# A change to a kernel

A Trainium2 kernel in raw Bass. Each change is traced through the code before it is run; then its result is given, and at the end why.

## The inputs

From the reference program:

~~~python
D_MODEL = 1024
BATCH = 1
SEQ = 512
DEPTH = 2
GROUP_WIDTH = 256
MIX_WIDTH = 4 * GROUP_WIDTH
Q_BLOCK = 128
EPS = 1e-6
D_FF = 2816
A_HEADS = 4
A_HEAD_DIM = 64
IDX_HEADS = 8
IDX_DIM = 32
TOPK_MAX = 256
REL_BUCKETS = 32
REL_MAX_DIST = 128
B_HEADS = 4
B_KEY_DIM = 32
B_VAL_DIM = 64
B_GATE_RANK = 16
B_GATE_TAU = 16.0
B_CHUNK = 64
C_CHANNELS = 256
C_KERNEL = 31
D_HEADS = 4
D_Q_RANK = 256
D_KV_RANK = 128
D_NOPE = 64
D_ROPE = 32
D_V = 64
D_QK = D_NOPE + D_ROPE
ROPE_THETA = 10000.0
IN_WIDTHS = (
    A_HEADS * A_HEAD_DIM, A_HEADS * A_HEAD_DIM, A_HEADS * A_HEAD_DIM,
    IDX_HEADS * IDX_DIM, IDX_DIM, IDX_HEADS,
    B_HEADS * B_KEY_DIM, B_HEADS * B_KEY_DIM, B_HEADS * B_VAL_DIM,
    B_GATE_RANK, B_HEADS * B_VAL_DIM,
    2 * C_CHANNELS,
    D_Q_RANK, D_KV_RANK, D_ROPE,
)
IN_WIDTH = sum(IN_WIDTHS)
N_EVEN = (DEPTH + 1) // 2
N_ODD = DEPTH // 2
HEAD_DIM = 64
ATT_HEADS = D_MODEL // (2 * HEAD_DIM)
ATT_WIDTH = ATT_HEADS * HEAD_DIM
ATT_BLOCK = 128
def setup_inputs(seed=0):
    out = dict(first_inputs(seed))
    for name, value in second_inputs(seed + 1).items():
        if name != "x":
            out[name + "_2"] = value
    return out
def setup_inputs(seed=0):
    import zlib
    import numpy as np
    out = dict(_drawn_inputs(seed))
    spreads = {}
    factors = {'a_q_norm': 6.361,
     'a_k_norm': 6.045,
     'd_qa_norm': 6.422,
     'd_kva_norm': 2.993,
     'd_q_norm': 6.984,
     'd_k_norm': 7.126,
     's5_a_re_2': 200.0,
     'rg_conv_b_2': 4.158,
     'rg_b_r_2': 64.0,
     'rg_b_i_2': 42.476,
     's5_a_im_2': 56.68,
     's5_log_dt_2': 60.368,
     's5_b_re_2': 64.0,
     's5_b_im_2': 64.0,
     's5_c_re_2': 64.0,
     's5_c_im_2': 64.0}
    for name, (base, spread) in spreads.items():
        noise = np.random.default_rng([zlib.crc32(name.encode()), seed]).standard_normal(out[name].shape)
        drawn = base * np.exp(spread * noise) if base else spread * noise
        out[name] = __import__('jax').numpy.asarray(drawn.astype(out[name].dtype))
    for name, factor in factors.items():
        out[name] = (out[name] * factor).astype(out[name].dtype)
    return out
~~~

## The kernel

This version passes the check below. Parts that the changes do not touch are left out, as marked.

~~~python
import math
from itertools import count
import numpy as np
import concourse.bass as bass
from concourse import mybir
from contextlib import ExitStack
F32 = mybir.dt.float32
F32R = mybir.dt.float32r
I32 = mybir.dt.int32
ALU = mybir.AluOpType
ACT = mybir.ActivationFunctionType
AX = mybir.AxisListType
P = 128
SEQ = 512
TB = SEQ // P
D = 1024
KD = D // P
# ... lines 18 to 24 left out
A_HEADS, A_DIM = 4, 64
# ... lines 26 to 31 left out
E_HEADS, E_DIM, E_ROPE = 8, 64, 16
# ... lines 33 to 127 left out
def row_starts(rows):
    out, at = {}, 0
# ... lines 130 to 175 left out
for _b, (_n, _c) in enumerate(E_BLOCKS):
    for _c in range(2):
        E_SEQ.append(("z", _b, _c, _n, 2 * (_b % 2) + _c))
        E_SEQ += E_AFTER.get(2 * _b + _c, [])
E_Z = [t for t in E_SEQ if t[0] == "z"]
# ... lines 181 to 188 stand in the diff
class Stage:
    def __init__(self, before, loads, result, ffn):
        self.loads, self.result, self.is_ffn = loads, result, ffn
        self.units, self.splits, self.results, self.ffns, self.slots = before
    def after(self):
        n = len(self.loads)
        return (self.units + n, self.splits + 1, self.results + self.result, self.ffns + self.is_ffn,
                [self.slots[q] + sum(l for m, l in enumerate(self.loads) if self.slot(m) == q) for q in range(SLOTS)])
# ... lines 197 to 203 left out
STAGES, _before = {}, (0, 0, 0, 0, [0] * SLOTS)
# ... lines 205 to 208 left out
    STAGES[_n] = Stage(_before, _loads, _n[0] != "in", _ffn)
# ... lines 210 to 236 left out
    def by(self, layer, k):
        return self.start + layer * self.per + k
# ... lines 239 to 241 left out
def program(nc, I, out):
    ctx = ExitStack()
    with ctx:
        at = {}
# ... lines 246 to 250 left out
        def sem(name, per=0, start=0):
            return Sem(ctx.enter_context(nc.semaphore(name)), per, start)
# ... lines 253 to 258 left out
        bias = sb("bias", [P, A_HEADS, SEQ])
# ... lines 260 to 271 left out
        arena = sb("arena", [P, 46, SEQ])
# ... lines 273 to 278 left out
        xn_lo = over("xn_lo", [P, KD, SEQ], "xn")
        xn_hi = over("xn_hi", [P, KD, SEQ], "hpad")
# ... lines 281 to 287 left out
        def C(name):
            a, w = CONST_COLS[name]
            if a >= CONST_W - PRO_W:
                a -= CONST_W - PRO_W
                return arena[:, 12:14, :].rearrange("p t c -> p (t c)")[:, a:a + w]
            return cst[:, a:a + w]
        def T(n):
            return arena[:, n, :]
        def W(n):
            return scratch[:, n, :]
        ident = C("ident")
# ... lines 299 to 305 left out
        t_dcq, t_dckv, t_kpe, t_dv, t_dq, t_dk = [19, 20], 21, 22, 23, [25, 26, 27, 28], [29, 30, 31, 32]
# ... lines 307 to 310 left out
        t_hraw, t_hsq, t_hr, t_hn = [0, 1], [2, 36], [37, 39], [40, 41]
        t_ab, t_qe, t_kdt, t_um = 23, 44, 42, 9
        t_o, t_osq, t_or = [10, 20], [39, 41], [2, 36]
        t_bm = [0, 1, 40]
# ... lines 315 to 320 left out
        k_gain, k_rot = b_mn[64:96, :], b_la[64:96, :]
# ... lines 322 to 341 left out
        s5_x = arena[:, 2:10, :].rearrange("p a (g m) -> p (a g) m", m=P)
        s5_xt = scratch[:, 9:11, :].rearrange("p a (g s c) -> p (a g) s c", s=S5_L, c=SSM_C)
        s5_qm = scratch[:, 0:8, :].rearrange("p a (g m) -> p (a g) m", m=P)
        s5_qt = arena[:, 10:12, :].rearrange("p a (g s c) -> p (a g) s c", s=S5_L, c=SSM_C)
        s5_tm = arena[:, 22:30, :].rearrange("p a (g m) -> p (a g) m", m=P)
        s5_wv = nc.alloc_sbuf_tensor_at("s5_wv", [P, SSM_G, P], F32, offset=at["hpad"])
        s5_u = [T(38), T(39), T(41), T(42)]
        s5_sin, s5_cos = bias[:, :, :], arena[:, 34:38, :]
        s5_vs, s5_yt = [T(18), T(19)], [T(43), T(44)]
# ... lines 351 to 356 stand in the diff
                                                                               for i in range(11)]
        ldt = sb("ldt", [96, 1])
        def power(t, at, i):
            v = T(t).rearrange("p (i g) -> p g i", g=SSM_G)[:, GQ * i:GQ * (i + 1), at:at + S5_L]
# ... lines 361 to 369 left out
        o_xc, o_r, o_i, o_gel = 9, 17, 25, 33
# ... lines 371 to 377 left out
        pro_ps = sem("pro_ps")
# ... lines 379 to 394 left out
        u_lo = sem("u_lo")
        unit_ps = sem("unit_ps")
        xn_hi_ready = sem("xn_hi_ready")
        xn_lo_ready = sem("xn_lo_ready")
# ... lines 399 to 423 left out
        mn_x = sem("mn_x", 11)
# ... lines 425 to 436 left out
        at_ps = sem("at_ps", TB)
        at_sb = sem("at_sb", 2 * TB)
# ... lines 439 to 451 left out
        dn_r = sem("dn_r", 8)
        dn_x = sem("dn_x", 8)
# ... lines 454 to 460 stand in the diff
        att_exp = sem("att_exp", 32)
# ... lines 462 to 472 left out
        tab_sin = sem("tab_sin")
# ... lines 474 to 509 left out
        oz_sb = sem("oz_sb")
        cv = sem("cv")
        og_ps = sem("og_ps")
        og_sb = sem("og_sb")
# ... lines 514 to 518 left out
        o_sqrt = sem("o_sqrt")
        o_gx = sem("o_gx")
# ... lines 521 to 527 stand in the diff
        HYB_UNITS = D_UNITS + A_UNITS
        BM = [u for u, (m, h, tb) in enumerate(HYB_UNITS) if m == "A" and tb > 0]
        block = ctx.enter_context(nc.Block())
        def sp_unit(sp, st, n, used=None):
            if used is not None and n < SLOTS:
                sp.e.wait_ge(w_used.h, used - 1 + (st.slot(n) // 2 != st.slot(0) // 2))
            elif st.units + n >= SLOTS:
# ... lines 535 to 723 left out
        def split_product(ps, slot, t, hi, lo, start, stop, M=P):
# ... lines 725 to 735 left out
        def pe_ffn(pe, st, n, order=tuple(range(KD))):
# ... lines 737 to 780 left out
            with pe.e.Fori(0, NF // SLOTS - 1) as i:
                for q in range(SLOTS):
                    pe.e.wait_ge(u_lo.h, u0 + SLOTS * i + (SLOTS + q + 1))
                    pe.e.wait_ge(h_lo_ready.h, f * NF + SLOTS * i + (SLOTS + q + 1))
                    hi, lo = [t[:, bass.ds(SLOTS * i + (SLOTS + q), 1), :].rearrange("p a c -> p (a c)") for t in (h_hi, h_lo)]
# ... lines 786 to 801 left out
        def pe_z(pe, st):
            ni = 0
            for n, t in enumerate(Z_SEQ):
# ... lines 805 to 807 left out
                if t[0] == "idx":
# ... lines 809 to 812 left out
                    N = (tb + 1) * P
# ... lines 814 to 906 left out
        def pe_mixers(pe):
# ... lines 908 to 956 left out
            pe.e.wait_ge(at_sb.h, at_sb.by(pe.l, 2 * TB))
# ... lines 958 to 975 left out
        def pe_attention(pe, units, ops):
            U = len(units)
            for i in range(U + 6):
                if i < U:
                    ops["ready"](pe, i)
                    m, h, tb = units[i]
                    if i >= 3:
                        pe.e.wait_ge(att_exp.h, att_exp.by(pe.l, i - 2))
# ... lines 984 to 994 stand in the diff
                    if u >= 2:
                        pe.e.wait_ge(att_pt.h, att_pt.by(pe.l, u - 1))
                    for b in range(units[u][2] + 1):
                        mm = nc.tensor.transpose(pb[2 + u % 2][:, b * P:(b + 1) * P],
                                                 p_buf(units, u)[:, b * P:(b + 1) * P], ident)
# ... lines 1000 to 1012 left out
                if u >= 0 and u % 8 == 7:
# ... lines 1014 to 1017 left out
                    for tb in range(TB):
                        mm = nc.tensor.transpose(pb[5][:, tb * P:(tb + 1) * P], o_buf(units, p)[:, tb * P:(tb + 1) * P], ident)
                    mm.then_inc(att_y.h, 1)
        def hyb_qk(m, h):
            if m == "D":
                return T(t_dq[h])[0:D_QK, :], T(t_dk[h])[0:D_QK, :]
            r = 64 * (h % 2)
# ... lines 1025 to 1034 stand in the diff
            return v[:, b, h * 64:(h + 1) * 64]
        def hyb_ready(eng, u):
            if u in (3, 5):
                pe_out_mean(eng, (u - 3) // 2)
            if u == 2:
                eng.e.wait_ge(o_sq.h, o_sq.by(eng.l, 1))
                eng.e.wait_ge(dn_ln.h, dn_ln.by(eng.l, 8))
                eng.e.wait_ge(mn_ln.h, mn_ln.by(eng.l, 7))
            if u == 8:
# ... lines 1044 to 1050 stand in the diff
                eng.e.wait_ge(pro_sb.h, 4 + 2 + A_HEADS)
            if u in BM:
                eng.e.wait_ge(att_bm.h, att_bm.by(eng.l, BM.index(u) + 1))
        HYB = dict(qk=hyb_qk, mask=hyb_mask, v=hyb_v, ready=hyb_ready)
        def att_free(pe, m):
            if m in (4, 5):
# ... lines 1057 to 1063 stand in the diff
            return T(e_q + h // 2)[r:r + 64, :], T(e_k + h // 2)[r:r + 64, :]
# ... lines 1065 to 1076 stand in the diff
            nz = 0
            for t in E_SEQ:
# ... lines 1079 to 1218 left out
        def _(e):
# ... lines 1220 to 1228 left out
            for k in range(KD):
# ... lines 1230 to 1234 left out
                mm.then_inc(pro_ps.h, 1)
# ... lines 1236 to 1240 left out
            for i in range(4):
                nc.tensor.transpose(pb[ROW_BANKS[i]][:, 0:P], rows[:, i, :], ident).then_inc(pro_ps.h, 1)
# ... lines 1243 to 1245 left out
            for h in range(A_HEADS):
                nc.tensor.matmul(pb[4 + h][:, :], C("flip"), arena[:, 8 + h, :], start=True, stop=True).then_inc(pro_ps.h, 1)
# ... lines 1248 to 1266 left out
            pe_out(pe, STAGES["out", "odd"], Y_ODD, lambda pe, m: None)
            pe_mean(pe, post_turn(2), 2)
            pe_ffn(pe, STAGES["ffn", "odd"], n + 3)
            pe_mean(pe, post_turn(3), 3)
            for n in range(2 * TB):
                q, tb = n // TB, n % TB
                pe.e.wait_ge(x_ready.h, X1 + 3 * KD + 4 * (q + 1))
                if n >= 4:
# ... lines 1275 to 1281 stand in the diff
            for k in range(KD):
                act.e.wait_ge(x_ready.h, n * KD + (k + 1))
                nc.scalar.activation(T(SQ + k), x[:, k, :], ACT.Square).then_inc(sq_done.h, 1)
        def act_norm(act, n, st=None):
            act_squares(act, n)
            act.e.wait_ge(norm_ps.h, turn(n) + 1)
            nc.scalar.activation(T(RT), pb[MEAN_BANK][:, :], ACT.Ln, bias=C("eps")).then_inc(norm_ln.h, 1)
            act.e.wait_ge(norm_ln.h, turn(n) + 1)
            nc.scalar.activation(T(RT), T(RT), ACT.Exp, scale=-0.5).then_inc(norm_r.h, 1)
            if st:
                for k in range(KD):
# ... lines 1293 to 1295 left out
                    nc.scalar.activation(chunk_hi(st, k), xn[:, k, :], ACT.Copy).then_inc(xn_hi_ready.h, 1)
        def act_late_norm(act, n, st, g, order=tuple(range(KD))):
            if n == 0:
                act_units(act, st, 0, 2)
            else:
                for j, k in enumerate(order):
# ... lines 1302 to 1304 left out
                    nc.scalar.activation(xn_hi[:, k, :], x[:, k, :], ACT.Identity, scale=g(k)).then_inc(xn_hi_ready.h, 1)
# ... lines 1306 to 1309 left out
            nc.scalar.activation(gain_r, pb[MEAN_BANK][:, :], ACT.Ln, bias=C("eps")).then_inc(norm_ln.h, 1)
            act.e.wait_ge(norm_ln.h, turn(n) + 1)
            nc.scalar.activation(gain_r, gain_r, ACT.Exp, scale=-0.5).then_inc(norm_r.h, 1)
            if n == 0:
                for k in range(KD):
                    nc.scalar.activation(xn_hi[:, k, :], x[:, k, :], ACT.Identity, scale=g(k)).then_inc(xn_hi_ready.h, 1)
                for h in range(A_HEADS):
                    act.e.wait_ge(pro_ps.h, KD + 4 + 2 + h + 1)
                    nc.scalar.activation(bias[:, h, :], pb[4 + h][:, :], ACT.Copy).then_inc(pro_sb.h, 1)
# ... lines 1319 to 1324 left out
        def act_ffn(act, st, then=None):
# ... lines 1326 to 1364 left out
        def act_z(act, st):
# ... lines 1366 to 1369 left out
            for n, t in enumerate(Z_SEQ):
                bank = pb[n % 4]
                if t[0] == "idx":
                    _, tb, h = t
                    N = (tb + 1) * P
# ... lines 1375 to 1383 left out
                elif t[0] == "z":
# ... lines 1385 to 1403 left out
                    for i in Z_RSTD.get(label, ()):
                        act.e.wait_ge(mn_ps.h, mn_ps.by(act.l, i + 1))
                        if i == 5:
                            act.e.wait_ge(mn_x.h, mn_x.by(act.l, 1))
                        rstd(act, pb[MEAN_BANKS[i]][:, :], T(t_zr[i]), mn_ln, mn_r, i + 1)
                else:
# ... lines 1410 to 1412 left out
                    act.e.wait_ge(mn_x.h, mn_x.by(act.l, 6))
# ... lines 1414 to 1429 left out
        def act_mixers(act):
            for i in range(8 + 1):
                if i < 8:
                    act.e.wait_ge(dh_ps.h, dh_ps.by(act.l, i + 1))
                    if i >= 2:
                        act.e.wait_ge(dn_x.h, dn_x.by(act.l, i - 1))
# ... lines 1436 to 1438 left out
                    nc.scalar.activation(T(t_hsq[i % 2])[0:w, :], pb[i % 2][0:w, :], ACT.Square).then_inc(dh_sq.h, 1)
                    nc.scalar.activation(T(t_hraw[i % 2])[0:w, :], pb[i % 2][0:w, :], ACT.Copy).then_inc(dh_sq.h, 1)
# ... lines 1441 to 1449 stand in the diff
                    act.e.wait_ge(kt_ps.h, kt_ps.by(act.l, 1))
                    nc.scalar.activation(T(t_kdt), pb[7][:, :], ACT.Copy).then_inc(kt_sb.h, 1)
                if i == 2:
                    for q in range(2):
                        act.e.wait_ge(dv_ps.h, dv_ps.by(act.l, q + 1))
                        act.e.wait_ge(g_exp.h, g_exp.by(act.l, 4))
                        nc.scalar.activation(T(t_dv + q), pb[4 + q][:, :], ACT.Copy).then_inc(dv_sb.h, 1)
# ... lines 1457 to 1463 left out
            act.e.wait_ge(mn_x.h, mn_x.by(act.l, 11))
# ... lines 1465 to 1470 stand in the diff
                nc.scalar.activation(T(t_o[pr]), pb[4 + pr][:, :], ACT.Copy).then_inc(o_sq.h, 1)
# ... lines 1472 to 1476 left out
        def act_attention(act, units, ytile, st, order, mixed, then, first=None):
            U = len(units)
            for i in range(U + 6):
                if first:
                    first(act, i)
                if i < U:
                    N = (units[i][2] + 1) * P
# ... lines 1484 to 1487 left out
                    nc.scalar.activation(p_buf(units, i)[:, 0:N], pb[(0, 1, 4)[i % 3]][:, 0:N], ACT.Exp,
                                         bias=nmax[:, c:c + 1], accum_out=psum_[:, c:c + 1]).then_inc(att_exp.h, 1)
# ... lines 1490 to 1501 left out
                if u >= 0 and u % 8 == 7:
                    act.e.wait_ge(att_y.h, att_y.by(act.l, u // 8 + 1))
                    o = pb[5][:, :]
                    nc.scalar.activation(xn_hi[:, ytile(u // 8), :], o, ACT.Copy).then_inc(xn_hi_ready.h, 1)
                    nc.scalar.activation(y[:, ytile(u // 8), :], o, ACT.Copy).then_inc(y_att.h, 1)
# ... lines 1507 to 1527 left out
        def act_even(act):
# ... lines 1529 to 1546 left out
            for t in E_SEQ:
                if t[0] == "z":
# ... lines 1549 to 1557 left out
                    if n == "v":
                        act.e.wait_ge(q_pow.h, 3 * S5_Q)
                        nc.scalar.activation(e_vv[:, 2 * c:2 * c + 2, (b % 2) * 256:(b % 2 + 1) * 256],
                                             bank[:, :].rearrange("p (q c) -> p q c", q=2), ACT.Copy).then_inc(ez_sb.h, 1)
# ... lines 1562 to 1569 left out
                elif t[0] == "cd":
# ... lines 1571 to 1573 left out
                    nc.scalar.activation(T(e_d2), pb[7][:, :], ACT.Copy, scale=-1.0).then_inc(cd_sb.h, 1)
                elif t[0] == "wv":
                    for h in range(2):
                        n = 2 * t[1] + h
                        act.e.wait_ge(wv_ps.h, n + 1)
                        nc.scalar.activation(s5_wv[:, 4 * n:4 * n + 4, :].rearrange("p g m -> p (g m)"), pb[2 + n % 4][:, :],
                                             ACT.Copy).then_inc(wv_sb.h, 1)
                elif t[0] == "ang":
                    act.e.wait_ge(par.h, 50)
                    nc.scalar.activation(s5_sin, s5_sin, ACT.Sin, scale=TWO_PI).then_inc(tab_sin.h, 1)
                    nc.scalar.activation(s5_cos, s5_cos, ACT.Sin, scale=TWO_PI).then_inc(tab_sin.h, 1)
                elif t[0] == "tab":
                    act.e.wait_ge(tab.h, 8)
                    nc.scalar.activation(T(e_sin), T(45), ACT.Sin).then_inc(tab_sin.h, 1)
                    act.e.wait_ge(tab.h, 16)
                    nc.scalar.activation(T(e_cos), W(10), ACT.Sin).then_inc(tab_sin.h, 1)
                elif t[0] == "v":
# ... lines 1591 to 1594 left out
                    nc.scalar.activation(s5_vs[i % 2], pb[2 + i % 2][:, :], ACT.Copy).then_inc(v_sb.h, 1)
                elif t[0] == "y":
                    i = t[1]
                    act.e.wait_ge(yy_ps.h, i + 1)
# ... lines 1599 to 1604 stand in the diff
                    act.e.wait_ge(w_used.h, nu + c // 2)
                else:
                    act.e.wait_ge(glu_ps.h, c // 2 + 1)
                nc.scalar.activation(T(e_glu + c), pb[2 + c][:, :], ACT.Sigmoid).then_inc(glu_sb.h, 1)
        def act_post(act, m, st):
# ... lines 1610 to 1617 left out
            nc.scalar.activation(T(RT2), pb[MEAN_BANK][:, :], ACT.Ln, bias=C("eps")).then_inc(norm_ln.h, 1)
            act.e.wait_ge(norm_ln.h, post_turn(m) + 1)
            nc.scalar.activation(T(RT2), T(RT2), ACT.Exp, scale=-0.5).then_inc(norm_r.h, 1)
        def act_gates(act, b):
            for g in range(2):
                for m in (2 * b, 2 * b + 1):
                    act.e.wait_ge(og_ps.h, 4 * b + 2 * g + m % 2 + 1)
                    bcol = R2["rg_b_i_2" if g else "rg_b_r_2"] + m
                    nc.scalar.activation(T((o_i if g else o_r) + m), pb[4 + 2 * g + m % 2][:, :], ACT.Sigmoid,
                                         bias=col2[:, bcol:bcol + 1]).then_inc(og_sb.h, 1)
        def act_decay(act, half):
            act.e.wait_ge(og_sb.h, 2 * KD // 2 * (half + 1))
            act.e.wait_ge(sp_step.h, SP_STEPS)
            ks = range(LRU_HALF * half, LRU_HALF * (half + 1))
            for k in ks:
                if half:
                    act.e.wait_ge(o_b.h, k - LRU_HALF + 1)
                nc.scalar.activation(o_fac[k % LRU_HALF], T(o_r + k), ACT.Tanh, scale=spc[:, 7, k:k + 1]).then_inc(o_th.h, 1)
            for k in ks:
                act.e.wait_ge(o_th.h, k + 1)
                nc.scalar.activation(T(o_r + k), T(o_r + k), ACT.Exp, scale=spc[:, 7, k:k + 1]).then_inc(o_a.h, 1)
        def act_sqrt(act, half):
# ... lines 1640 to 1645 stand in the diff
            for n in range(2 * KD):
# ... lines 1647 to 1663 stand in the diff
            act_units(act, then, SLOTS, KD)
            act_units(act, STAGES["ffn", "odd"], 0, 2)
        @block.scalar
        def _(e):
# ... lines 1668 to 1670 left out
            for i, n in enumerate(R1):
                e.dma_start(rows[R1[n]:R1[n] + 2 * KD, 0, :],
                            I[n].rearrange("l (k p) -> (l k) p", p=P)).then_inc(rows_in.h, 16)
            for l in range(DEPTH):
# ... lines 1675 to 1684 left out
                if l == 0:
                    half = BIAS_N // 2
                    bv4 = arena[0:A_HEADS, 20:22, 0:half]
                    for q in range(2):
                        act.e.wait_ge(pro_ps.h, q + 1)
                        nc.scalar.activation(bv4[:, q, :], pb[6 + q][0:A_HEADS, 0:half], ACT.Copy).then_inc(pro_sb.h, 1)
# ... lines 1691 to 1696 left out
            act.e.wait_ge(pro_ps.h, 2 + KD + 4)
            for i, (dst, n) in enumerate(((col1, NR1), (col2, NR2), (col3, NR3), (s5col, 3 * SSM_G))):
                dst = dst[:, 0:3, :].rearrange("p a c -> p (a c)") if dst is s5col else dst[:, :]
                nc.scalar.activation(dst, pb[ROW_BANKS[i]][:, 0:n], ACT.Copy).then_inc(pro_sb.h, 1)
# ... lines 1701 to 1719 left out
            act_attention(act, E_UNITS, lambda p: p, STAGES["out", "even"], Y_EVEN, even_mixed, STAGES["ffn", "even"])
            act_post(act, 0, STAGES["out", "even"])
            act_late_norm(act, n + 1, STAGES["ffn", "even"], gain2(0))
            act_ffn(act, STAGES["ffn", "even"], STAGES["in", "odd"])
            act_post(act, 1, STAGES["ffn", "even"])
            act_late_norm(act, n + 2, STAGES["in", "odd"], lambda k: col1[:, R1["norm_mix_pre_2"] + KD + k:R1["norm_mix_pre_2"] + KD + k + 1])
            act_odd(act)
            act_post(act, 2, STAGES["out", "odd"])
            act_late_norm(act, n + 3, STAGES["ffn", "odd"], gain2(1))
# ... lines 1729 to 1735 stand in the diff
            nc.vector.tensor_tensor(T(SQ + 6), T(SQ + 6), T(SQ + 7), ALU.add).then_inc(sq_dve.h, 1)
        def dve_norm(dve, n, g, st=None):
# ... lines 1738 to 1746 left out
        def late_chunk(dve, st, g, j, k):
            dve.e.wait_ge(xn_hi_ready.h, st.splits * KD + j + 1)
            nc.vector.scalar_tensor_tensor(out=xn_lo[:, k, :], in0=x[:, k, :], scalar=g(k), in1=xn_hi[:, k, :].bitcast(F32),
                                           op0=ALU.mult, op1=ALU.subtract).then_inc(xn_lo_ready.h, 1)
        def split_chunk(dve, st, n, k):
            dve.e.wait_ge(xn_hi_ready.h, st.splits * KD + n + 1)
            nc.vector.tensor_tensor(xn_lo[:, k, :], xn[:, k, :], chunk_hi(st, k).bitcast(F32),
                                    ALU.subtract).then_inc(xn_lo_ready.h, 1)
        def split_rest(slot):
            nc.vector.tensor_tensor(w_lo[:, slot, :, :].rearrange("p k c -> p (k c)"), wunit[:, slot, :],
                                    w_hi[:, slot, :, :].rearrange("p k c -> p (k c)").bitcast(F32),
                                    ALU.subtract).then_inc(u_lo.h, 1)
        def dve_ffn(dve, st, n, then=None):
# ... lines 1760 to 1762 left out
            with dve.e.Fori(0, NF // 2) as i:
                for c in range(2):
# ... lines 1765 to 1775 left out
                    hi, lo = [t[:, bass.ds(2 * i + c, 1), :].rearrange("p a c -> p (a c)") for t in (h_hi, h_lo)]
# ... lines 1777 to 1787 left out
        def dve_results(dve, st, take, then, g, order=tuple(range(KD))):
# ... lines 1789 to 1804 left out
        def dve_units(dve, st, a, b):
            for n in range(a, b):
                dve.e.wait_ge(u_hi.h, st.units + n + 1)
                split_rest(st.slot(n))
# ... lines 1809 to 1829 left out
                    nc.vector.tensor_tensor(dg, dg, C("causal"), ALU.add).then_inc(idx_mask.h, 1)
# ... lines 1831 to 1859 left out
        def dve_z_gate(dve):
# ... lines 1861 to 1864 left out
            nc.vector.tensor_tensor(b_la, b_mn, T(t_ab), ALU.subtract).then_inc(g_b.h, 1)
# ... lines 1866 to 1873 left out
            nc.vector.tensor_tensor(chunks(T(t_ab)), end, b, ALU.subtract).then_inc(g_b.h, 1)
            nc.vector.tensor_tensor(chunks(b_la), b, mid, ALU.subtract).then_inc(g_b.h, 1)
# ... lines 1876 to 1880 left out
        def dve_z_norm(dve, which):
            for i in which:
# ... lines 1883 to 1887 left out
                nc.vector.scalar_tensor_tensor(out=T(t), in0=T(t), scalar=cur[:, col:col + 1], in1=T(t_zr[r]),
                                               op0=ALU.mult, op1=ALU.mult).then_inc(mn_x.h, 1)
        def dve_z(dve, st):
            ni = nc_ = nt = 0
            for n in range(2, NZU):
                dve_units(dve, st, n, n + 1)
# ... lines 1894 to 1899 left out
                    dve_z_gate(dve)
                dve_z_norm(dve, Z_NORMED.get(n, ()))
# ... lines 1902 to 1910 stand in the diff
            nc.vector.tensor_tensor(um, pb[6 + c % 2][:, 0:256], C("headblk"), ALU.mult).then_inc(u_msk.h, 1)
            dve.e.wait_ge(u_msk.h, u_msk.by(dve.l, c + 1))
# ... lines 1913 to 1918 left out
        def dve_inside(dve, tb):
            dve.e.wait_ge(at_ps.h, at_ps.by(dve.l, tb + 1))
            for q in range(2):
                r = slice(64 * q, 64 * q + 64)
                src = pb[4 + tb % 2][r, :].rearrange("p (h c) -> p h c", h=B_HEADS)[:, :, r]
                tri = C("tri")[r, :].unsqueeze(1).to_broadcast([64, B_HEADS, B_CHUNK])
                nc.vector.tensor_tensor(att_diag[r, tb, :, r], src, tri, ALU.mult).then_inc(at_sb.h, 1)
        def dve_mixers(dve):
# ... lines 1927 to 1933 left out
            nc.vector.scalar_tensor_tensor(out=k_rot, in0=T(t_kpe)[64:96, :], scalar=kcol, in1=C("cos96")[64:96, :],
                                           op0=ALU.mult, op1=ALU.mult).then_inc(mn_x.h, 1)
            for i in range(8 + 1):
                if i == 1:
# ... lines 1938 to 1940 left out
                    dve.e.wait_ge(mn_x.h, mn_x.by(dve.l, 8))
                    nc.vector.tensor_tensor(k_rot, k_rot, k_gain, ALU.add).then_inc(mn_x.h, 1)
                if 1 <= i < 5:
                    u = i - 1
                    dve.e.wait_ge(dr_ps.h, dr_ps.by(dve.l, u + 2))
                    nc.vector.tensor_tensor(T(t_hr[u % 2])[0:D_QK, :], pb[3][0:D_QK, :], C("sin96")[0:D_QK, :],
                                            ALU.mult).then_inc(dr_s.h, 1)
                if i < 8:
                    dve.e.wait_ge(dn_r.h, dn_r.by(dve.l, i + 1))
                    dve.e.wait_ge(dh_sq.h, dh_sq.by(dve.l, 2 * i + 2))
                if i < 4:
# ... lines 1952 to 1954 left out
                    nc.vector.scalar_tensor_tensor(out=T(t_hn[i % 2])[0:D_QK, :], in0=T(t_hraw[i % 2])[0:D_QK, :],
                                                   scalar=cur[0:D_QK, col:col + 1], in1=T(t_hr[i % 2])[0:D_QK, :],
# ... lines 1957 to 1972 stand in the diff
                        col = RL["c_norm"] + ct
                        nc.vector.scalar_tensor_tensor(out=T(t_hc[ct]), in0=T(t_hc[ct]), scalar=cur[:, col:col + 1], in1=T(t_cr),
                                                       op0=ALU.mult, op1=ALU.mult).then_inc(mn_x.h, 1)
                top = HEAD_TOP + sum(HEAD_ROUNDS[:i])
                dve_top(dve, top, top + HEAD_ROUNDS[i])
            dve_top(dve, HEAD_END, HEAD_END + END_ROUNDS)
        def hyb_out_norm(dve, i):
            if i >= 2:
                top = HEAD_END + END_ROUNDS + i - 2
# ... lines 1982 to 1988 left out
        def dve_attention(dve, units, st, order, then, first=None):
            U = len(units)
            for i in range(U + 2):
                if i < U:
                    N = (units[i][2] + 1) * P
                    c = i % 4
                    dve.e.wait_ge(att_s.h, att_s.by(dve.l, i + 1))
# ... lines 1996 to 2004 left out
                if i >= 2:
                    u = i - 2
                    N = (units[u][2] + 1) * P
# ... lines 2008 to 2010 left out
                    nc.vector.tensor_copy(pt_buf(units, u)[:, 0:N], pb[2 + u % 2][:, 0:N]).then_inc(att_pt.h, 1)
# ... lines 2012 to 2027 left out
        def dve_post(dve, m, st, gp, then=None, g=None):
# ... lines 2029 to 2049 left out
        def dve_even(dve):
# ... lines 2051 to 2262 left out
            for i in range(8 + 1):
# ... lines 2264 to 2268 left out
                if i >= 1:
                    u = i - 1
                    t = T((e_q if u % 2 == 0 else e_k) + u // 2)
# ... lines 2272 to 2277 stand in the diff
            dve_units(dve, STAGES["in", "odd"], 2, 4)
            V.memset(xpad[:, :, 0:LRU_TAPS - 1], 0.0).then_inc(pad_zero.h, 1)
            def squares(half):
                for k in range(LRU_HALF * half, LRU_HALF * (half + 1)):
                    dve.e.wait_ge(o_a.h, k + 1)
                    dve.e.wait_ge(cv.h, LRU_TAPS * (k + 1))
                    tt(xpad[:, k, 0:SEQ], T(o_r + k), T(o_r + k), ALU.mult).then_inc(o_a2.h, 1)
                for k in range(LRU_HALF * half, LRU_HALF * (half + 1)):
                    dve.e.wait_ge(o_a2.h, k + 1)
                    fac = o_fac[k % LRU_HALF]
                    stt(fac, xpad[:, k, 0:SEQ], 1.0, fac, ALU.add, ALU.mult).then_inc(o_q.h, 1)
            def scans(half):
                for k in range(LRU_HALF * half, LRU_HALF * (half + 1)):
                    dve.e.wait_ge(og_sb.h, 2 * KD // 2 * (half + 1))
                    tt(T(o_i + k), T(o_i + k), T(o_xc + k), ALU.mult).then_inc(o_gx.h, 1)
                for k in range(LRU_HALF * half, LRU_HALF * (half + 1)):
                    dve.e.wait_ge(o_gx.h, k + 1)
                    dve.e.wait_ge(o_sqrt.h, k + 1)
# ... lines 2296 to 2312 stand in the diff
                for j in range(LRU_TAPS):
                    w = R2["rg_conv_w_2"] + j * KD + k
                    w = col2[:, w:w + 1]
                    src = xpad[:, k, j:j + SEQ]
                    if j == 0:
                        b = R2["rg_conv_b_2"] + k
                        ins = ts(T(o_xc + k), src, w, col2[:, b:b + 1], ALU.mult, ALU.add)
                    else:
# ... lines 2321 to 2337 stand in the diff
        def _(e):
            dve = Eng(e)
            e.sem_inc(h_full.h, h_full.start)
            nc.vector.memset(relb[32:64, :], NEG).then_inc(relb_neg.h, 1)
            for k in range(KD):
                dve.e.wait_ge(pro_ps.h, 2 + k + 1)
# ... lines 2344 to 2392 left out
        def pool_pairs(pool, t, chunks=None):
            if chunks is not None:
                pool.e.wait_ge(xn_lo_ready.h, chunks)
# ... lines 2396 to 2405 left out
        def pool_units(pool, st, a, b):
            for n in range(a, b):
                q = st.slot(n)
                pool.e.wait_ge(u_hi.h, st.units + n + 1)
                nc.gpsimd.tensor_tensor(w_lo[:, q, :, :].rearrange("p k c -> p (k c)"), wunit[:, q, :],
                                        w_hi[:, q, :, :].rearrange("p k c -> p (k c)").bitcast(F32),
                                        ALU.subtract).then_inc(u_lo.h, 1)
# ... lines 2413 to 2416 left out
        def pool_mixers(pool):
# ... lines 2418 to 2421 left out
            for u in range(4):
                nc.gpsimd.tensor_scalar(kdm[u], W(w_e1n), C("headcol")[:, u:u + 1], None, ALU.mult).then_inc(b_kd.h, 1)
                dst = T(t_dq[u])[0:D_QK, :]
                pool.e.wait_ge(dn_x.h, dn_x.by(pool.l, u + 1))
                nc.gpsimd.tensor_tensor(dst, T(t_hn[u % 2])[0:D_QK, :], C("cos96")[0:D_QK, :], ALU.mult).then_inc(dr_c.h, 1)
# ... lines 2427 to 2432 stand in the diff
        def pool_attention(pool):
            for n, u in enumerate(BM):
                _, h, tb = HYB_UNITS[u]
                if n == 0:
                    pool.e.wait_ge(top_done.h, top_done.by(pool.l, 3))
                    pool.e.wait_ge(pro_sb.h, 4 + 2 + A_HEADS)
                if n >= 3:
                    pool.e.wait_ge(att_s.h, att_s.by(pool.l, BM[n - 3] + 1))
                nc.gpsimd.tensor_tensor(T(t_bm[n % 3])[:, 0:(tb + 1) * P], bias[:, h, SEQ - (tb + 1) * P:],
# ... lines 2442 to 2514 left out
    I = {n[3:]: nc.dram_tensor(n, a.shape, mybir.dt.from_np(a.dtype), kind="ExternalInput").ap()
         for n, a in arrays.items()}
# ... lines 2517 to 2520 left out
~~~

## The check

Each version is built for the chip and then run in the instruction-level simulator with its race detector on. The run must end, and the outputs must be finite and agree with the reference within bounds. A version can fail by a data race, a semaphore race, a deadlock, NaN or inf, wrong values, a read of memory that it has not written, or a refusal by the build. The simulator fills memory that was never written with NaN and refuses most reads of bytes that still belong to an earlier tile.

## Change 1, to the kernel above

~~~diff
--- before.py
+++ after.py
@@ -181,8 +181,9 @@
 MAGIC = float(1.5 * 2 ** 23)
 USE_ODD = len(E_BLOCKS) + 2
 DMA_ODD = [USE_ODD // 2] * 2
-GATES_AT = {5: 0, 7: 1, 9: 2, 11: 3}
+GATES_AT = {5: 0, 6: 1, 8: 2, 9: 3}
 LRU_HALF = 4
+GEL_LOOP = 6
 SLOTS = 4
 UNITS = 3 * NF
 assert NF % 2 == 0 and (2 * NF) % SLOTS == 0 and KD == 8
@@ -351,6 +352,9 @@
         s5_h = [T(20), T(21), T(31), T(40)]
         s5_a = [[T(30), W(9)], [T(45), W(10)]]
         rope_t = [T(32), T(33)]
+        ln_hi, ln_lo = [nc.alloc_sbuf_tensor_at(n, [P, SEQ], F32R, offset=at["arena"] + t * SEQ * 4)
+                        for n, t in (("ln_hi", 22), ("ln_lo", 23))]
+        one_r = nc.alloc_sbuf_tensor_at("one_r", [P, P], F32R, offset=at["arena"] + 24 * SEQ * 4)
         s5col = sb("s5col", [P, 12, SSM_G])
         c_are, c_aim, c_ldt, c_ard, c_r, c_fr, c_fre, c_fim, c_r8, c_fr8, c_sfre, c_sfim = [s5col[:, i, :] for i in range(12)]
         c_dt, c_th, c_n, c_sin, c_cos, c_nre, c_nim, c_den, c_t1, c_t2, c_f2 = [T(21)[:, i * SSM_G:(i + 1) * SSM_G]
@@ -454,7 +458,7 @@
         dr_ps = sem("dr_ps", 5)
         dr_s = sem("dr_s", 5)
         dr_c = sem("dr_c", 4)
-        dh_ready = sem("dh_ready", 4)
+        dh_ready = sem("dh_ready", 8)
         att_bm = sem("att_bm", 12)
         att_s = sem("att_s", 32)
         att_max = sem("att_max", 32)
@@ -521,7 +525,7 @@
         o_b = sem("o_b")
         o_h = sem("o_h")
         y_lru = sem("y_lru")
-        fin_ps = sem("fin_ps")
+        ln_split = sem("ln_split")
         fin_sb = sem("fin_sb")
         D_UNITS = [("D", h, tb) for h in range(D_HEADS) for tb in range(TB)]
         A_UNITS = [("A", h, tb) for h in range(A_HEADS) for tb in range(TB)]
@@ -984,11 +988,13 @@
                     s = pb[(0, 1, 4)[i % 3]]
                     N = (tb + 1) * P
                     q, k = ops["qk"](m, h)
-                    msk, lo = ops["mask"](m, h, tb, i)
+                    masks, lo = ops["mask"](m, h, tb, i)
                     if lo:
                         nc.tensor.matmul(s[:, 0:lo], q[:, tb * P:N], k[:, 0:lo], start=True, stop=True)
                     nc.tensor.matmul(s[:, lo:N], q[:, tb * P:N], k[:, lo:N], start=True, stop=False)
-                    nc.tensor.matmul(s[:, lo:N], ident, msk, start=False, stop=True).then_inc(att_s.h, 1)
+                    for n, (one, msk) in enumerate(masks):
+                        mm = nc.tensor.matmul(s[:, lo:N], one, msk, start=False, stop=(n == len(masks) - 1))
+                    mm.then_inc(att_s.h, 1)
                 if 2 <= i < U + 2:
                     u = i - 2
                     pe.e.wait_ge(att_exp.h, att_exp.by(pe.l, u + 1))
@@ -1025,10 +1031,10 @@
             return T(t_aq[h // 2])[r:r + 64, :], T(t_ak[h // 2])[r:r + 64, :]
         def hyb_mask(m, h, tb, u):
             if m == "D":
-                return C("causal"), tb * P
+                return [(ident, C("causal"))], tb * P
             if tb == 0:
-                return bias[:, h, SEQ - P:SEQ], 0
-            return T(t_bm[BM.index(u) % 3])[:, 0:(tb + 1) * P], 0
+                return [(ident, bias[:, h, SEQ - P:SEQ])], 0
+            return [(ident, T(t_bm[BM.index(u) % 3])[:, 0:(tb + 1) * P])], 0
         def hyb_v(m, h, b):
             t = t_dv if m == "D" else t_av
             v = arena[:, t:t + 2, :].rearrange("p t c -> p (t c)").rearrange("p (b c) -> p b c", b=TB)
@@ -1044,7 +1050,7 @@
                 eng.e.wait_ge(on_ln.h, on_ln.by(eng.l, 2))
             m, h, tb = HYB_UNITS[u]
             if m == "D" and tb == 0:
-                eng.e.wait_ge(dh_ready.h, dh_ready.by(eng.l, h + 1))
+                eng.e.wait_ge(dh_ready.h, dh_ready.by(eng.l, 5 + h))
                 eng.e.wait_ge(dn_x.h, dn_x.by(eng.l, 5 + h))
             if m == "A" and h == 0 and tb == 0:
                 eng.e.wait_ge(mn_x.h, mn_x.by(eng.l, 4))
@@ -1057,7 +1063,7 @@
                 pe.e.wait_ge(att_on.h, att_on.by(pe.l, 27 + m))
             elif m == 3:
                 pe.e.wait_ge(y_att.h, y_att.by(pe.l, 4))
-        E_UNITS = [("E", h, tb) for h in range(E_HEADS) for tb in range(TB)]
+        E_UNITS = [("E", h, tb) for h in range(E_HEADS) for tb in reversed(range(TB))]
         e_vv = arena[:, e_v:e_v + 4, :]
         def even_qk(m, h):
             r = 64 * (h % 2)
@@ -1065,12 +1071,15 @@
         def even_ready(eng, u):
             if u == 0:
                 eng.e.wait_ge(glu_sb.h, 4)
+                eng.e.wait_ge(ln_split.h, 1)
             m, h, tb = E_UNITS[u]
-            if tb == 0 and h % 2 == 0:
+            if tb == TB - 1 and h % 2 == 0:
                 eng.e.wait_ge(rot_ready.h, 2 * (h // 2) + 2)
             if u == 0:
                 eng.e.wait_ge(ez_sb.h, len(E_Z))
-        EVEN = dict(qk=even_qk, mask=lambda m, h, tb, u: (C("lnmult")[:, SEQ - (tb + 1) * P:], 0),
+        def even_mask(m, h, tb, u):
+            return [(one_r[:, :], t[:, SEQ - (tb + 1) * P:]) for t in (ln_hi, ln_lo)], 0
+        EVEN = dict(qk=even_qk, mask=even_mask,
                     v=lambda m, h, b: e_vv[:, b, h * E_DIM:(h + 1) * E_DIM], ready=even_ready)
         def pe_even(pe, norms):
             inc = [0, 0]
@@ -1275,7 +1284,7 @@
                     pe.e.wait_ge(fin_sb.h, n - 3)
                 for k in range(4):
                     mm = nc.tensor.transpose(pb[FIN_BANKS[n % 4]][:, k * P:(k + 1) * P], x[:, 4 * q + k, tb * P:(tb + 1) * P], ident)
-                mm.then_inc(fin_ps.h, 1)
+                mm.then_inc(pro_ps.h, 1)
         LN_EXP = "natural_log_exp_and_others"
         def act_squares(act, n):
             nc.scalar.preload_act_table_set(LN_EXP)
@@ -1441,9 +1450,9 @@
                 if i >= 1:
                     u = i - 1
                     act.e.wait_ge(dn_ps.h, dn_ps.by(act.l, u + 1))
-                    if 2 <= u < 6:
+                    if u >= 2:
                         act.e.wait_ge(dh_ready.h, dh_ready.by(act.l, u - 1))
-                    elif u >= 6:
+                    if u >= 6:
                         act.e.wait_ge(dn_x.h, dn_x.by(act.l, u - 1))
                     rstd(act, pb[2][0:D_QK, :], T(t_hr[u % 2])[0:D_QK, :], dn_ln, dn_r, u + 1)
                 if i == 1:
@@ -1465,6 +1474,7 @@
             for ct in range(2):
                 nc.scalar.activation(y[:, 4 + ct, :], T(t_hc[ct]), ACT.Silu).then_inc(y_conv.h, 1)
             nc.scalar.preload_act_table_set(LN_EXP)
+            act.e.wait_ge(dh_ready.h, dh_ready.by(act.l, 8))
             for pr in range(2):
                 act.e.wait_ge(o_ps.h, o_ps.by(act.l, pr + 1))
                 nc.scalar.activation(T(t_osq[pr]), pb[4 + pr][:, :], ACT.Square)
@@ -1599,6 +1609,8 @@
                     if i >= 2:
                         act.e.wait_ge(y_out.h, 16 * S5_L * (i - 1))
                     nc.scalar.activation(s5_yt[i % 2], pb[7][:, :], ACT.Gelu_apprx_tanh).then_inc(s5_gelu.h, 1)
+            nc.scalar.activation(one_r[:, :], ident, ACT.Copy)
+            nc.scalar.activation(ln_hi[:, :], C("lnmult"), ACT.Copy).then_inc(tab_sin.h, 1)
             nu += 1
             for c in range(4):
                 if c % 2:
@@ -1640,6 +1652,9 @@
             for k in range(LRU_HALF * half, LRU_HALF * (half + 1)):
                 act.e.wait_ge(o_q.h, k + 1)
                 nc.scalar.activation(o_fac[k % LRU_HALF], o_fac[k % LRU_HALF], ACT.Sqrt, scale=-1.0).then_inc(o_sqrt.h, 1)
+        def act_gelu(act, k):
+            act.e.wait_ge(oz_sb.h, KD + k + 1)
+            nc.scalar.activation(T(o_gel + k), T(o_gel + k), ACT.Gelu_apprx_tanh).then_inc(og_sb.h, 1)
         def act_odd(act):
             act.e.wait_ge(pad_zero.h, 1)
             st, then = STAGES["in", "odd"], STAGES["out", "odd"]
@@ -1647,17 +1662,22 @@
                 act_units(act, st, n + 4, min(n + 5, 2 * KD))
                 if n in GATES_AT:
                     act_gates(act, GATES_AT[n])
-                if n in (7, 11):
-                    act_decay(act, (n - 7) // 4)
-                if n in (10, 14):
-                    act_sqrt(act, (n - 10) // 4)
+                if n in (6, 10):
+                    act_decay(act, (n - 6) // 4)
+                if n in (9, 12):
+                    act_sqrt(act, (n - 9) // 3)
+                if n == 13:
+                    for k in range(GEL_LOOP - 1):
+                        act_gelu(act, k)
+                if n == 14:
+                    act_gelu(act, GEL_LOOP - 1)
             act_units(act, then, 0, 2)
-            for k in range(KD):
-                act.e.wait_ge(oz_sb.h, KD + k + 1)
-                nc.scalar.activation(T(o_gel + k), T(o_gel + k), ACT.Gelu_apprx_tanh).then_inc(og_sb.h, 1)
+            act_gelu(act, GEL_LOOP)
             for k in range(KD):
                 if k == 0:
                     act.e.wait_ge(unit_ps.h, st.units + 2 * KD)
+                if k == 3:
+                    act_gelu(act, GEL_LOOP + 1)
                 act.e.wait_ge(y_lru.h, k + 1)
                 nc.scalar.activation(xn_hi[:, k, :], T(o_xc + k), ACT.Copy).then_inc(xn_hi_ready.h, 1)
                 act_units(act, then, k + 2, min(k + 3, SLOTS))
@@ -1729,7 +1749,7 @@
             act_ffn(act, STAGES["ffn", "odd"])
             act_post(act, 3, STAGES["ffn", "odd"])
             for n in range(2 * TB):
-                act.e.wait_ge(fin_ps.h, n + 1)
+                act.e.wait_ge(pro_ps.h, 2 + KD + 4 + A_HEADS + n + 1)
                 nc.scalar.activation(arena[:, n, :], pb[FIN_BANKS[n % 4]][:, :], ACT.Copy).then_inc(fin_sb.h, 1)
         def dve_pair(dve, t):
             dve.e.wait_ge(sq_done.h, t * KD + KD)
@@ -1902,9 +1922,9 @@
                 dve_top(dve, nt, nt + Z_ROUNDS[n])
                 nt += Z_ROUNDS[n]
         HEAD_TOP = sum(Z_ROUNDS)
-        HEAD_ROUNDS = [2, 2, 1, 1, 1, 1, 1, 1, 1]
+        HEAD_ROUNDS = [2, 2, 2, 2, 1, 0, 0, 0, 0]
         HEAD_END = HEAD_TOP + sum(HEAD_ROUNDS)
-        END_ROUNDS = 4
+        END_ROUNDS = 6
         def dve_chunk(dve, c):
             dve.e.wait_ge(u_ps.h, u_ps.by(dve.l, c + 1))
             um = Sst(1) if c == 0 else T(t_um)[:, (c % 2) * 256:(c % 2) * 256 + 256]
@@ -1957,16 +1977,13 @@
                                                    op0=ALU.mult, op1=ALU.mult).then_inc(dn_x.h, 1)
                 elif i < 8:
                     col = RL["d_k_norm"]
-                    if i == 4:
-                        dve.e.wait_ge(mn_x.h, mn_x.by(dve.l, 9))
                     nc.vector.scalar_tensor_tensor(out=T(t_dk[i - 4])[0:D_NOPE, :], in0=T(t_hraw[i % 2])[0:D_NOPE, :],
                                                    scalar=cur[0:D_NOPE, col:col + 1], in1=T(t_hr[i % 2])[0:D_NOPE, :],
-                                                   op0=ALU.mult, op1=ALU.mult)
-                    nc.vector.tensor_tensor(T(t_dk[i - 4])[64:96, :], k_rot, T(t_hr[i % 2])[64:96, :], ALU.mult).then_inc(dn_x.h, 1)
+                                                   op0=ALU.mult, op1=ALU.mult).then_inc(dn_x.h, 1)
+                if 4 <= i < 8:
+                    dve_inside(dve, i - 4)
                 if 1 <= i < NCH:
                     dve_chunk(dve, i - 1)
-                if i >= 4 and i < 8:
-                    dve_inside(dve, i - 4)
                 if i == 7:
                     dve.e.wait_ge(mn_r.h, mn_r.by(dve.l, 7))
                     for ct in range(2):
@@ -2272,6 +2289,8 @@
                     dve.e.wait_ge(rot_s.h, u + 1)
                     dve.e.wait_ge(rot_c.h, u + 1)
                     tt(t, t, rope_t[u % 2], ALU.add).then_inc(rot_ready.h, 1)
+            dve.e.wait_ge(tab_sin.h, 5)
+            tt(ln_lo[:, :], C("lnmult"), ln_hi[:, :].bitcast(F32), ALU.subtract).then_inc(ln_split.h, 1)
         def dve_odd(dve):
             V = nc.vector
             ts, tt, stt = V.tensor_scalar, V.tensor_tensor, V.scalar_tensor_tensor
@@ -2296,17 +2315,25 @@
                     tt(T(o_i + k), T(o_i + k), o_fac[k % LRU_HALF], ALU.mult).then_inc(o_b.h, 1)
                     dve.e.wait_ge(o_b.h, k + 1)
                     V.tensor_tensor_scan(T(o_xc + k), T(o_r + k), T(o_i + k), 0.0, ALU.mult, ALU.add).then_inc(o_h.h, 1)
-            st = STAGES["in", "odd"]
+            def gated(k):
+                dve.e.wait_ge(o_h.h, k + 1)
+                dve.e.wait_ge(og_sb.h, 2 * KD + k + 1)
+                tt(T(o_xc + k), T(o_xc + k), T(o_gel + k), ALU.mult).then_inc(y_lru.h, 1)
+            st, then = STAGES["in", "odd"], STAGES["out", "odd"]
             dve.e.wait_ge(norm_r.h, turn(3 * DEPTH + 2) + 1)
             for n in range(2 * KD):
                 k = n
                 dve.e.wait_ge(unit_ps.h, st.units + n + 1)
                 dst = xpad[:, n, LRU_TAPS - 1:] if n < KD else T(o_gel + n - KD)
                 tt(dst, pb[IN_BANKS[n % 4]][:, :], gain_r, ALU.mult).then_inc(oz_sb.h, 1)
-                if n in (10, 14):
-                    squares((n - 10) // 4)
-                if n in (11, 15):
-                    scans((n - 11) // 4)
+                if n in (8, 12):
+                    squares((n - 8) // 4)
+                if n in (10, 13):
+                    scans((n - 10) // 3)
+                if n == 14:
+                    for k in range(GEL_LOOP - 1):
+                        gated(k)
+                    dve_units(dve, then, 0, 2)
                 if n >= KD:
                     continue
                 dve.e.wait_ge(oz_sb.h, k + 1)
@@ -2321,17 +2348,13 @@
                         dve.e.wait_ge(cv.h, LRU_TAPS * k + j)
                         ins = stt(T(o_xc + k), src, w, T(o_xc + k), ALU.mult, ALU.add)
                     ins.then_inc(cv.h, 1)
-            then = STAGES["out", "odd"]
-            dve_units(dve, then, 0, 2)
-            for k in range(KD + 1):
-                if k < KD:
-                    dve.e.wait_ge(o_h.h, k + 1)
-                    dve.e.wait_ge(og_sb.h, 2 * KD + k + 1)
-                    tt(T(o_xc + k), T(o_xc + k), T(o_gel + k), ALU.mult).then_inc(y_lru.h, 1)
-                if k:
-                    dve.e.wait_ge(xn_hi_ready.h, then.splits * KD + k)
-                    tt(xn_lo[:, k - 1, :], T(o_xc + k - 1), xn_hi[:, k - 1, :].bitcast(F32), ALU.subtract).then_inc(xn_lo_ready.h, 1)
-                    dve_units(dve, then, k + 1, min(k + 2, SLOTS))
+            for k in range(KD):
+                dve.e.wait_ge(xn_hi_ready.h, then.splits * KD + k + 1)
+                dve.e.wait_ge(y_lru.h, k + 1)
+                tt(xn_lo[:, k, :], T(o_xc + k), xn_hi[:, k, :].bitcast(F32), ALU.subtract).then_inc(xn_lo_ready.h, 1)
+                if k < KD - GEL_LOOP + 1:
+                    gated(GEL_LOOP - 1 + k)
+                dve_units(dve, then, k + 2, min(k + 3, SLOTS))
             dve_units(dve, then, SLOTS, KD)
             dve_units(dve, STAGES["ffn", "odd"], 0, 2)
         @block.vector
@@ -2427,6 +2450,12 @@
                 pool.e.wait_ge(dr_c.h, dr_c.by(pool.l, u + 1))
                 pool.e.wait_ge(dr_s.h, dr_s.by(pool.l, u + 2))
                 nc.gpsimd.tensor_tensor(dst, dst, T(t_hr[u % 2])[0:D_QK, :], ALU.add).then_inc(dh_ready.h, 1)
+            pool.e.wait_ge(mn_x.h, mn_x.by(pool.l, 9))
+            for u in range(4, 8):
+                pool.e.wait_ge(dn_r.h, dn_r.by(pool.l, u + 1))
+                pool.e.wait_ge(dh_ready.h, dh_ready.by(pool.l, u))
+                nc.gpsimd.tensor_tensor(T(t_dk[u - 4])[64:96, :], k_rot, T(t_hr[u % 2])[64:96, :], ALU.mult).then_inc(dh_ready.h, 1)
+            pool.e.wait_ge(dh_ready.h, dh_ready.by(pool.l, 8))
             for pr in range(2):
                 pool.e.wait_ge(o_n.h, o_n.by(pool.l, pr + 1))
                 nc.gpsimd.tensor_tensor(y[:, 2 + pr, :], T(t_o[pr]), T(t_br[pr]), ALU.mult).then_inc(y_b.h, 1)
~~~

### Trace

1. The diff in order.
 - `GATES_AT` moves gates to n = 5, 6, 8, 9; `GEL_LOOP = 6` is new.
 - `ln_hi`, `ln_lo`, `one_r` become F32R views of arena tiles 22, 23, 24.
 - `dh_ready` goes from 4 to 8 per layer. `fin_ps` is dropped for `pro_ps`; `ln_split` is new.
 - Masks become lists of (stationary, moving) pairs; the even mask uses `one_r` with `ln_hi` and `ln_lo`.
 - `E_UNITS` reverses tb, and the `rot_ready` wait moves to tb = 3.
 - ACT rstd waits change, with a `dh_ready` 8 wait before `t_osq`.
 - ACT odd: decay at 6 and 10, sqrt at 9 and 12, gelu 0..4 at 13, 5 at 14, 6 and 7 in the tail.
 - `HEAD_ROUNDS` and `END_ROUNDS` are redistributed; `dve_inside` precedes `dve_chunk`.
 - The `k_rot` multiply moves from DVE to Pool.
 - DVE odd: squares at 8 and 12, scans at 10 and 13, `gated` 0..4 and `dve_units(dve, then, 0, 2)` at 14, with a new tail.

2. `pro_ps` as the final counter. The prologue gives 2 + 8 + 4 + 4 = 18; the bias copy already waits for `KD + 4 + 2 + h + 1`, at most 18. The final wait is `2 + KD + 4 + A_HEADS + n + 1` = 19 for n = 0 and 26 for n = 7. PE alone increments at both places, in order. Counts agree.

3. Even mask. Who writes tiles 22 to 24 before PE reads them? They lie in `s5_tm` (22..29). ACT writes `one_r` and `ln_hi` after its loop waits for every `yy_ps`, which covers the y products. `tab_sin` had two increments from "ang" and two from "tab"; `ln_hi` makes five, matching `dve.e.wait_ge(tab_sin.h, 5)`. DVE writes `ln_lo`, `ln_split` rises, and PE waits for it at u = 0. `one_r` precedes `ln_hi` on ACT, which the Trainium skill calls a strict FIFO. All-ident `one_r` with hi plus lo reproduces the fp32 mask nearly exactly. Start and stop flags: QK starts, the last mask stops.

4. Reversed tb. Unit 0 of each head is tb = 3; the `rot_ready` wait now fires there for even h, before the other three and before odd h. The PV code's column choice is in left-out lines; printed lines index through `units[u][2]`. Nothing printed contradicts the order.

5. Pool `k_rot`. For u = 4, Pool waits `mn_x` 9 (the DVE add into `k_rot`), `dn_r` 5, `dh_ready` 4, then raises `dh_ready` to 5; u = 7 gives 8. Could ACT overwrite `t_hr[0]` for u = 6 before Pool's read for u = 4? ACT waits `dh_ready` 5 and `dn_x` 5 there; for u = 7 it waits 6 and 6. PE needs `5 + h` for head h. The write to tile 39 through `t_osq` stands behind `dh_ready` 8, and so does ACT's attention work, so later writers driven by exp are also behind the last Pool read.

6. Mixer order on DVE. At i = 4 `dve_inside(0)` now precedes `dve_chunk(3)`, so DVE blocks on `at_ps` 1 first. Whether PE issues that product without needing chunk 3 is in left-out lines; no finding. Rounds: 11 + 4 before, 9 + 6 after, both 15, so later `top` indices agree.

7. Odd gates and decay. Gates give four `og_sb` each: 8 after n = 6, 16 after n = 9, as `act_decay(0)` at 6 and `act_decay(1)` at 10 need. `act_sqrt(0)` at 9 needs DVE squares at 8; those need `o_a` from ACT n = 6. Scans at DVE 10 need sqrt from ACT 9. `act_decay(1)` at ACT 10 needs `o_b` 1..4 from DVE 10. Squares(1) at 12, sqrt(1) at ACT 12, scans(1) at 13 follow. No cycle. The reuse of `k` at n = 14 is harmless, since `n >= KD` continues.

8. Gelu and tail. Gelu 4 needs `oz_sb` 13, from DVE n = 12; gelu 5 needs 14, from n = 13. `gated(0..4)` at DVE 14 needs `og_sb` 21, from ACT 13. Gelu 6 needs `oz_sb` 15, raised at the start of DVE 14. The tail gates 5, 6, 7 at k = 0, 1, 2; gelu 7 comes on ACT before its fourth copy, which needs only `y_lru` 4. It ends without a cycle.

9. `dve_units(dve, then, 0, 2)` at n = 14. `split_rest` ends in `.then_inc(u_lo.h, 1)`, and `pool_units` increments the same `u_lo`. PE reads `u_lo` as a running count, as in `u0 + SLOTS * i + (SLOTS + q + 1)`. Which engine makes the low parts of "in","odd" units 4..15? The DVE loop prints none beyond 2 and 3, which leaves Pool; its call is left out. Before, DVE reached this block after its n = 15 wait, `st.units + 16`, so PE had consumed unit 15 and its low part was counted. Now DVE has waited only for `st.units + 15`, that is unit 14.

10. Is Pool's increment for unit 15 ordered by another route? DVE waits `u_hi` for next-stage units 0 and 1, made by ACT after its loop. They take slots 0 and 1, formerly units 12 and 13; unit 15 sits in slot 3. ACT's preceding waits are `oz_sb` 14 and those inside `act_units`, which are left out. None printed names unit 15's low part. So `u_lo` can reach `st.units + 16` either by Pool's unit 15 or by DVE's next-stage unit 0, and PE's wait for unit 15 can be met by the wrong one. By contrast, at the stage's start ACT waits `pad_zero`, which DVE raises after units 2 and 3, before Pool can see unit 4: that handover is ordered, this one is not.

11. Next-stage units 2 and 3 follow `xn_hi_ready`, which follows ACT's `unit_ps` wait for `st.units + 2 * KD`, so those close.

12. Ranking: step 9 is the only fault the printed lines support; values would often still be right because Pool usually runs ahead, but two unordered increments can meet one wait. Unseen lines in steps 4 and 6 stay open. The forecast is a semaphore race on `u_lo`, with moderate confidence.

Verdict before the run: it fails with a semaphore race (chance of passing: 40 in 100).

### Result

The version failed with a semaphore race.

~~~text
SemaphoreRace: DVE (I-15658) increments semaphore 125:u_lo from 416 to 417 and is not ordered after PE (I-8549)'s wait for it >= 416, which can be met by Pool (I-16312) (incremented it to 416) and also by this update: on hardware the wait may pass after either.
~~~

## Trying a fix

Steps 9 and 10 found it: DVE's 417 on `u_lo` is next-stage unit 0, Pool's 416 is unit 15, and PE waits for 416. DVE's split can follow its `unit_ps` wait for `st.units + 16`, as before the change; only that call moves back, leaving the early `gated` calls.

~~~diff
--- before.py
+++ after.py
@@ -2334,5 +2334,4 @@
                     for k in range(GEL_LOOP - 1):
                         gated(k)
-                    dve_units(dve, then, 0, 2)
                 if n >= KD:
                     continue
@@ -2349,4 +2348,5 @@
                         ins = stt(T(o_xc + k), src, w, T(o_xc + k), ALU.mult, ALU.add)
                     ins.then_inc(cv.h, 1)
+            dve_units(dve, then, 0, 2)
             for k in range(KD):
                 dve.e.wait_ge(xn_hi_ready.h, then.splits * KD + k + 1)
~~~

PE raises `unit_ps` for unit 15 after its wait on `u_lo` for 416, and DVE sees that count at n = 15 before splitting unit 0. The later increment is therefore ordered. Counts stay equal, and PE's unit 15 needs nothing from the moved call, so no cycle appears. The early gates still need only ACT's first gelus. The remaining risk is a second fault in the new tail or in left-out lines that the stop hid; a pass is likely. Chance of passing: 86 in 100.

The patched version passed the check.

The run confirms the order that the move restores; it was not made on a chip. The patch cures the fault and gives up the early split of units 0 and 1, not the early gates. The call inside the loop under `if n == 15:` would do equally. PE's order of `u_lo` wait and `unit_ps` increment rests on left-out lines. "need only ACT's first gelus" is false: `gated` also waits for `o_h`.

## Why change 1 failed

For a wait for at least a count, an increment that it did not count is safe when ordered after the wait, or after the increments that the wait counted. The message names the first order as missing; since it reports a race, the second was missing too. Before the change, DVE's n = 15 wait on `unit_ps` stood in front of the next-stage split and gave that order.

If Pool were late, PE could take the last unit's `w_lo` before Pool had written it. A chip could then give wrong sums, since the engines synchronise only through semaphores, as the Trainium skill's architecture page states; not run there.

The trace in hindsight. The forecast was right and by the true cause. Steps 9 and 10 decided it, and both hold: the n = 14 block has waited only to `st.units + 15`, and two engines could bring the shared count to the value that PE awaits. Recounted, 18 and 19 to 26 for `pro_ps`, five for `tab_sin`, rounds of 15, and `og_sb` 21 for `gated(4)` hold as well.

Step 9 gave Pool units 4 to 15 by elimination, its call being left out; the message confirms Pool for the last one. Step 10's slot numbers rest partly on left-out lines. The failure did not settle the doubt of step 4; the patched version keeps those lines and passed in the simulator.

To carry over. When work that raises a counter shared by two engines moves earlier, check for each wait that does not count its increment that the increment is still ordered after that wait, or after the increments that the wait counts.
